# A change to a kernel

A Trainium2 kernel in raw Bass. Each change is traced through the code before it is run; then its result is given, and at the end why.

## The inputs

From the reference program:

~~~python
D_MODEL = 1024
BATCH = 1
SEQ = 256
DEPTH = 1
DEC_BATCH = 1
DEC_SEQ = 64
PAST_LEN = 128
CHUNK = 64
LEFT_CHUNKS = 8
ATT_WINDOW = LEFT_CHUNKS * CHUNK
BAND = ATT_WINDOW + CHUNK
N_HEADS = 16
HEAD_DIM = 64
D_ATT = N_HEADS * HEAD_DIM
MAX_REL = 128
N_REL = 2 * MAX_REL + 1
D_CONV = D_MODEL
CONV_WIDTH = 31
N_EXPERTS = 32
TOP_K = 4
D_EXPERT = D_MODEL
SWIGLU_LIMIT = 7.0
SWIGLU_ALPHA = 1.702
MOE_BLOCK = 128
LN_EPS = 1e-5
NEG_INF = -1e30
DN_ALPHA = (2 * DEPTH) ** 0.25
DN_BETA = (8 * DEPTH) ** -0.25
C_IN = 3 * D_ATT + 2 * D_CONV + 2 * D_MODEL
SPLITS = (D_ATT, 2 * D_ATT, 3 * D_ATT, 3 * D_ATT + D_CONV, 3 * D_ATT + 2 * D_CONV,
          3 * D_ATT + 2 * D_CONV + D_MODEL)
kernel_name = 'streaming_band_attn_conformer_conv_moe'
~~~

The reference program's inputs, by name, type and shape:

~~~text
x_prompt: float32 [1, 256, 1024]
x_sample: float32 [1, 64, 1024]
cache_k: float32 [1, 1, 128, 16, 64]
cache_v: float32 [1, 1, 128, 16, 64]
state_conv: float32 [1, 1, 30, 1024]
w_in: float32 [1, 1024, 7168]
b_in: float32 [1, 7168]
rel_bias: float32 [1, 16, 257]
w_att_o: float32 [1, 1024, 1024]
w_dw: float32 [1, 31, 1024]
b_dw: float32 [1, 1024]
conv_ln_g: float32 [1, 1024]
conv_ln_b: float32 [1, 1024]
w_pw: float32 [1, 1024, 1024]
w_out: float32 [1, 1024, 1024]
b_out: float32 [1, 1024]
ln1_g: float32 [1, 1024]
ln1_b: float32 [1, 1024]
w_router: float32 [1, 1024, 32]
b_router: float32 [1, 32]
w_gate: float32 [1, 32, 1024, 1024]
b_gate: float32 [1, 32, 1024]
w_up: float32 [1, 32, 1024, 1024]
b_up: float32 [1, 32, 1024]
w_down: float32 [1, 32, 1024, 1024]
b_down: float32 [1, 32, 1024]
ln2_g: float32 [1, 1024]
ln2_b: float32 [1, 1024]
~~~

## The kernel

This version passes the check below. Parts that the changes do not touch are left out, as marked.

~~~python
from contextlib import ExitStack
import concourse.bass as bass
from concourse import mybir
ALU = mybir.AluOpType
ACT = mybir.ActivationFunctionType
AXX = mybir.AxisListType.X
F32 = mybir.dt.float32
BF16 = mybir.dt.bfloat16
F16 = mybir.dt.float16
I32 = mybir.dt.int32
U32 = mybir.dt.uint32
P = 128
D = 1024
KC = D // P
NP_, NS_ = 256, 64
T = NP_ + NS_
TT = [(0, 128), (128, 128), (256, 64)]
H, HD = 16, 64
PAIRS = H // 2
PAST = 128
KW = 31
HALO = KW - 1
UEXT = 384
US = HALO + NP_ + HALO
CONVN = NP_ + HALO + NS_
E = 32
TOPK = 4
SLOTS = 32
Q = P // SLOTS
MAXB = T // SLOTS
KTOK_BANK = [3, 4, 5, 7, 3, 4]
STAY = [0, 9, 2, 7, 4, 1, 3, 5, 6]
ROUNDS = [1, 2, 4, 1, 3, 6, 3, 1, 2]
PASS = [31, 23, 11, 17, 26, 27, 12, 13, 28, 18, 8, 19, 30, 25, 16, 29, 14, 22, 21, 10, 15, 24, 20]
NR = len(PASS)
NV = 2 * NR
START = [sum(ROUNDS[:j]) for j in range(len(STAY) + 1)]
MAXREL = 128
NREL = 2 * MAXREL + 1
REV = 384
ALPHA = 2.0 ** 0.25
EPS = 1e-5
LIMIT = 7.0
SW_ALPHA = 1.702
SCALE = HD ** -0.5
NEG = -1e30
def encoder_step(nc, x_prompt, x_sample, cache_k, cache_v, state_conv, w_in, b_in, rel_bias, w_att_o,
# ... lines 48 to 50 left out
    rev_dram = nc.dram_tensor("rev_bias", [H, REV], F32, kind="Internal").ap()
    def rows(ap):
        return ap[0].rearrange("(c p) n -> p c n", p=P)
    w_in_v = rows(w_in).rearrange("p c (b s n) -> p c b s n", s=2, n=512)
    w_pw_v, w_att_v, w_out_v = (rows(w).rearrange("p c (s n) -> p c s n", s=2) for w in (w_pw, w_att_o, w_out))
    wg_v, wu_v, wd_v = (w[0].rearrange("e (p c) n -> e p c n", p=P) for w in (w_gate, w_up, w_down))
# ... lines 57 to 63 left out
    with ctx:
        WB = KC * D
        S0 = 6 * WB
        SB = ctx.enter_context(nc.sbuf_tensor("SB", [P, S0 + 8015], F32))
        PS = ctx.enter_context(nc.psum_tensor("PS", [P, 8, 512], F32))
        def view(off, *dims, rows=P):
            n = 1
            for d in dims:
                n *= d
            ap = SB[0:rows, off:off + n]
            if len(dims) == 2:
                ap = ap.rearrange("p (a b) -> p a b", a=dims[0])
            if len(dims) == 3:
                ap = ap.rearrange("p (a b c) -> p a b c", a=dims[0], b=dims[1])
            return ap
        def view16(off, dt, *dims, rows=P):
            n = 1
            for d in dims:
                n *= d
            ap = SB[0:rows, off:off + (n + 1) // 2].bitcast(dt)
            if len(dims) == 2:
                ap = ap.rearrange("p (a b) -> p a b", a=dims[0])
            if len(dims) == 3:
                ap = ap.rearrange("p (a b c) -> p a b c", a=dims[0], b=dims[1])
            return ap
        wbuf = [view(i * WB, KC, D) for i in range(6)]
        WG, WU, WD = (wbuf[2], wbuf[0]), (wbuf[1], wbuf[5]), (wbuf[4], wbuf[3])
        ring = [view(s * 4096, KC, 512) for s in range(2)]
# ... lines 92 to 108 left out
        vtok = view(3 * WB + 3072, 3, D)
        cv_tok = view(3 * WB + 6144, D)
        ckT = view(3 * WB + 7168, KC, P)
        x1T = view(3 * WB + 3072, KC, T)
        ln1g_half, ln1b_half = (view(3 * WB + 6144 + i * 512, 512) for i in range(2))
        ua = view(4 * WB, KC, T)
        zc = ua
        ga = view(4 * WB + 2560, KC, T)
        gb = view(4 * WB + 5120, KC, T)
        xT = view(5 * WB, KC, T)
        mixT = xT
# ... lines 120 to 140 left out
        ident = view(M0 + 1856, P)
        iota = view(M0 + 1984, E)
        gates = view(M0 + 2016, 3, E)
# ... lines 144 to 161 left out
        wr = view(M0 + 512, KC, E)
        br_bc = view(M0 + 256, E)
# ... lines 164 to 171 left out
        R0 = S0 + 2560
        lg = view(R0, 3, E)
        top8 = view(R0 + 96, 3, 8)
        idx8 = view(R0 + 120, 3, 8).bitcast(U32)
        idxf = view(R0 + 144, 3 * TOPK)
        e4 = view(R0 + 168, 3, 4)
        ssum = view(R0 + 180, 3)
        rs4 = view(R0 + 184, 3)
        ntop = view(R0 + 188, 3)
        term = view(R0 + 192, 3, TOPK, E)
        chosen = view16(R0 + 576, BF16, 3, E)
        sel0 = view(R0 + 2208, 3, SLOTS)
        above_at = view(R0 + 2304, NV, rows=E)
        less = view(R0 + 2352, NV, rows=1)
        later = view(R0 + 2400, NV, rows=1)
# ... lines 187 to 203 left out
        def sem(name):
            if name not in sems:
                sems[name] = ctx.enter_context(nc.semaphore(name))
            return sems[name]
        def apart(eng):
            eng.wait_ge(sem("tables_done"), 1)
        def load_half(eng, buf, src, name, h):
            eng.dma_start(buf[:, 4 * h:4 * h + 4, :], src[:, 4 * h:4 * h + 4, :]).then_inc(sem(f"{name}_{h}"), 16)
        def load_halves(eng, buf, src, name, used=None, count=None):
            for h in range(2):
                if used is not None:
                    eng.wait_ge(sem(used[h]), count)
                load_half(eng, buf, src, name, h)
        def weights(v, e):
            return v[bass.ds(e, 1)].rearrange("a p c n -> p (a c) n")
        def by_chunk(row):
            return row.rearrange("p (b c) -> p c b", c=KC)
        def x_part(tt, half):
            if tt < 2:
                return xs[:, D * tt + 512 * half:D * tt + 512 * half + 512]
            return xs[64 * half:64 * half + 64, 2 * D:2 * D + 512]
        def split(row):
            return row.rearrange("p (q h m) -> p q h m", q=Q, h=2)
        block = ctx.enter_context(nc.Block())
        @block.sync
        def _(sp):
# ... lines 230 to 245 left out
            def group(s, src, user, count):
                sp.wait_ge(sem(user), count)
                sp.dma_start(ring[s], src).then_inc(sem(f"ring{s}"), 16)
# ... lines 249 to 261 left out
            def bias_rows(k):
                return bass.AP(tensor=rev_dram.tensor, offset=k * (H // 2) * REV, ap=[[1, P], [REV, H // 2], [1, 2 * P]])
# ... lines 264 to 269 left out
            sp.wait_ge(sem("v_ready"), 6)
            sp.dma_start(nvp_v, vtok[:, 0:2, :]).then_inc(sem("v_out"), 16)
            sp.dma_start(nvs_v[PAST - NS_:PAST], vtok[0:NS_, 2, :]).then_inc(sem("v_out"), 16)
            sp.wait_ge(sem("ktok_ready"), 6)
            sp.dma_start(nkp_v, ktok[:, 0:2, :]).then_inc(sem("k_out"), 16)
# ... lines 275 to 281 left out
            sp.wait_ge(sem("bias_ready"), 1)
            sp.dma_start(ln1g_bc, ln1_g.broadcast_to([P, D])).then_inc(sem("ln1_in"), 16)
            sp.dma_start(ln1b_bc, ln1_b.broadcast_to([P, D])).then_inc(sem("ln1_in"), 16)
            for half in range(2):
                r, c = slice(64 * half, 64 * half + 64), slice(512 * half, 512 * half + 512)
                sp.dma_start(ln1g_half[r], ln1_g[:, c].broadcast_to([64, 512])).then_inc(sem("ln1_in"), 16)
                sp.dma_start(ln1b_half[r], ln1_b[:, c].broadcast_to([64, 512])).then_inc(sem("ln1_in"), 16)
            sp.dma_start(wr, rows(w_router)).then_inc(sem("wr_in"), 16)
            sp.dma_start(br_bc, b_router.broadcast_to([P, E])).then_inc(sem("wr_in"), 16)
            for s in range(2):
                group(s, w_out_v[:, :, s, :], "ao_mm", 4 * (s + 1))
            sp.wait_ge(sem("k_out"), 32)
            load_half(sp, WU[0], wu_v[0], "wu0", 1)
            load_half(sp, WU[1], wu_v[1], "wu1", 1)
            sp.wait_ge(sem("mix_ready"), KC)
            load_halves(sp, WD[0], wd_v[0], "wd0")
            sp.wait_ge(sem("out_mm"), 3)
            load_halves(sp, WG[1], wg_v[1], "wg1")
            load_half(sp, WU[1], wu_v[1], "wu1", 0)
            sp.wait_ge(sem("v_out"), 32)
            sp.wait_ge(sem("logit_mm"), 2)
            load_halves(sp, WD[1], wd_v[1], "wd1")
            sp.wait_ge(sem("tables_done"), 1)
            def expert(par, after, visit):
                used = sp.value_load(tbl[0:1, after], min_val=1, max_val=200)
                e = sp.value_load(order[0:1, visit], min_val=0, max_val=E - 1)
                load_halves(sp, WG[par], weights(wg_v, e), f"wg{par}", ["gate_half", "gate_done"], used)
                load_halves(sp, WU[par], weights(wu_v, e), f"wu{par}", ["up_half", "up_done"], used)
                load_halves(sp, WD[par], weights(wd_v, e), f"wd{par}", ["down_half", "down_done"], used)
# ... lines 311 to 319 left out
            sp.wait_ge(sem("gate_done"), used)
            sp.dma_start(WG[0][:, 0, :], ln2_g.broadcast_to([P, D])).then_inc(sem("ln2_in"), 16)
            sp.dma_start(WG[0][:, 1, :], ln2_b.broadcast_to([P, D])).then_inc(sem("ln2_in"), 16)
            for half in range(2):
                r = slice(64 * half, 64 * half + 64)
                for k, row in ((5, ln2_g), (6, ln2_b)):
                    sp.dma_start(WG[0][r, k, 0:512].rearrange("p (q m) -> p q m", q=Q),
                                 split(row)[:, :, half, :].broadcast_to([64, Q, P])).then_inc(sem("ln2_in"), 16)
            for tt in range(2):
                sp.wait_ge(sem(f"y{tt}_ready"), 1)
# ... lines 330 to 340 left out
            def link(ins):
                n[0] += 1
                ins.then_inc(sem("pool_chain"), 1)
                pool.wait_ge(sem("pool_chain"), n[0])
# ... lines 345 to 441 left out
        def _(act):
# ... lines 443 to 454 left out
            def tile(i, s, t, dst, func, col):
                act.wait_ge(sem("proj_mm"), i * 8 + (s * 4 + t + 1))
                c = s * 4 + t
                act.activation(dst[:, bass.ds(c, 1), :].rearrange("p a n -> p (a n)"), PS[:, t, 0:T], func,
                               bias=parT[:, bass.ds(col + c, 1)]).then_inc(sem("proj_evac"), 1)
# ... lines 460 to 497 left out
            def exps(j):
                pr = probs[j % 2]
                act.wait_ge(sem("scores_ready"), j + 1)
                k = 6 * (j % 2)
                for a, (o, w) in enumerate([(0, 256), (256, 256), (512, 128), (640, 128), (768, 192)]):
                    ins = act.activation(pr[:, o:o + w], pr[:, o:o + w], ACT.Exp, bias=nmax[:, k + a:k + a + 1],
                                         accum_out=psumr[:, k + a:k + a + 1])
                ins.then_inc(sem("exp_done"), 1)
            def evac_p(j):
                pt = pT[j % 2]
                act.wait_ge(sem("p_mm"), j + 1)
                if j == 0:
                    act.wait_ge(sem("conv_out"), 32)
                act.copy(pt[:, 0:512], PS[:, 3, :])
                act.copy(pt[:, 512:896], PS[:, 4, 0:384])
                act.copy(pt[0:64, 896:1024], PS[0:64, 4, 384:512]).then_inc(sem("pT_ready"), 1)
            def evac_o(j):
                act.wait_ge(sem("o_mm"), j + 1)
                act.copy(oT[:, j, :], PS[:, 5, 0:T]).then_inc(sem("o_ready"), 1)
            for b in range(6):
                tt, half = b // 2, b % 2
                r = TT[tt][1]
                act.wait_ge(sem("ktok_mm"), b + 1)
                act.copy(ktok[0:r, tt, half * 512:half * 512 + 512], PS[0:r, KTOK_BANK[b], :]).then_inc(sem("ktok_ready"), 1)
            exps(0)
            for j in range(PAIRS + 1):
# ... lines 524 to 530 left out
                if j + 1 < PAIRS:
                    exps(j + 1)
            def std1(tt):
                r = P
                act.wait_ge(sem("var1"), tt + 1)
                act.activation(rstd[0:r, tt:tt + 1], mv[0:r, tt, 1:2], ACT.Sqrt, bias=eps_c[0:r]).then_inc(sem("std1"), 1)
            def turned_x1(tt):
                act.wait_ge(sem("x1T_mm"), tt + 1)
                act.copy(x1T[:, :, P * tt:P * tt + P], PS[:, 2 * tt:2 * tt + 2, :].rearrange("p b (c n) -> p (b c) n", c=4))\
                   .then_inc(sem("x1T_a"), 1)
            act.wait_ge(sem("xr_ready"), 3)
            act.copy(xtok[64:128, 2, 0:512], xtok[0:64, 2, 512:D]).then_inc(sem("xr2_ready"), 1)
            act.wait_ge(sem("v_out"), 32)
            std1(0)
            std1(1)
            turned_x1(0)
            turned_x1(1)
            std1(2)
            for tt in range(3):
                act.wait_ge(sem("top_ready"), 1 + tt // 2)
                act.activation(e4[:, tt, :], top8[:, tt, 0:4], ACT.Exp, bias=ntop[:, tt:tt + 1],
                               accum_out=ssum[:, tt:tt + 1]).then_inc(sem("e4_ready"), 1)
            act.wait_ge(sem("rankT_mm"), 1)
            act.copy(rankT, PS[0:E, 5, 0:T]).then_inc(sem("rankT_ready"), 1)
            act.wait_ge(sem("tables_done"), 1)
            total = act.value_load(tbl[0:1, NV:NV + 1], min_val=1, max_val=200)
            with act.Fori(0, total) as i:
# ... lines 558 to 560 left out
                act.wait_ge(sem("down_done"), i + 1)
                act.copy(ysb, PS[:, 2, 256:512]).then_inc(sem("y_sb"), 1)
            for tt in range(3):
                act.wait_ge(sem("var2"), tt + 1)
# ... lines 565 to 570 left out
        def _(dve):
            n = [0]
            def link(ins):
                n[0] += 1
                ins.then_inc(sem("dve_chain"), 1)
                dve.wait_ge(sem("dve_chain"), n[0])
# ... lines 577 to 616 left out
            def over_chunks(ap, n):
                return ap.rearrange("p (a n) -> p a n", a=1).broadcast_to([P, KC, n])
# ... lines 619 to 623 left out
            def values(s, tt):
                dve.wait_ge(sem("v_mm"), [(0, 0), (0, 1), (0, 2), (1, 0), (1, 1)].index((s, tt)) + 1)
                for s in range(2) if tt == 2 else [s]:
                    c = slice(512 * s, 512 * s + 512)
                    r = slice(0, P) if tt < 2 else slice(64 * s, 64 * s + 64)
                    dve.tensor_tensor(vtok[0:TT[tt][1], tt, c], PS[r, 2 * s + tt if tt < 2 else 6, :], bv_bc[r, c], ALU.add)\
                       .then_inc(sem("v_ready"), 1)
# ... lines 631 to 640 left out
            def bias_cols(ap, b0, w):
                top = 2 * P - 1 - b0
                return ap[:, :, top:top - w:-1] if top >= w else ap[:, :, top::-1]
            def score(j):
                pr, rb = probs[j % 2], relb[j // 4]
                k, h0 = 6 * (j % 2), 2 * j % 8
                if j % 4 == 0:
                    dve.wait_ge(sem(f"relb{j // 4}_in"), 16)
                    link(dve.memset(rb[0:64, :, 0:64], NEG))
                dve.wait_ge(sem("score_mm"), j + 1)
                for o, w, c, b0 in [(0, 256, 0, 0), (512, 128, 256, 128)]:
                    dve.scalar_tensor_tensor(
                        pr[:, o:o + 2 * w].rearrange("p (h k) -> p h k", h=2), PS[:, 0:2, c:c + w], SCALE,
                        bias_cols(rb[:, h0:h0 + 2, :], b0, w), ALU.mult, ALU.add)
                for h in range(2):
                    r = slice(64 * h, 64 * h + 64)
                    ins = dve.scalar_tensor_tensor(
                        pr[r, 768:960].rearrange("p (h k) -> p h k", h=1), PS[r, 2, 0:192].rearrange("p (h k) -> p h k", h=1), SCALE,
                        bias_cols(rb[r, h0 + h:h0 + h + 1, :], 64 * h, 192), ALU.mult, ALU.add)
                link(ins)
                for a, (o, n, w) in enumerate([(0, 2, 256), (512, 2, 128), (768, 1, 192)]):
                    ins = dve.tensor_reduce(nmax[:, k + 2 * a:k + 2 * a + n],
                                            pr[:, o:o + n * w].rearrange("p (h k) -> p h k", h=n),
                                            AXX, ALU.max, negate=True)
                ins.then_inc(sem("scores_ready"), 1)
            def normalise(j):
                pr = probs[j % 2]
                k = 6 * (j % 2)
                dve.wait_ge(sem("exp_done"), j + 1)
                link(dve.reciprocal(rsum[:, k:k + 5], psumr[:, k:k + 5]))
                for a, (o, n, w) in enumerate([(0, 2, 256), (512, 2, 128), (768, 1, 192)]):
                    v = pr[:, o:o + n * w].rearrange("p (h k) -> p h k", h=n)
                    ins = dve.tensor_tensor(v, v, rsum[:, k + 2 * a:k + 2 * a + n].rearrange("p (h a) -> p h a", a=1)
                                            .broadcast_to([P, n, w]), ALU.mult)
                ins.then_inc(sem("probs_ready"), 1)
            score(0)
            for j in range(PAIRS):
# ... lines 678 to 681 left out
                    score(j + 1)
                dve.wait_ge(sem("pw_mm"), j + 1)
                dve.tensor_tensor(mixT[:, j, :], PS[:, 6 + j % 2, 0:T], gb[:, j, :], ALU.mult).then_inc(sem("pw_evac"), 1)
            for t in range(KC):
                dve.wait_ge(sem("ao_mm"), t + 1)
                ins = dve.tensor_tensor(ga[:, t, :], PS[:, t % 4, 0:T], ga[:, t, :], ALU.mult)
                link(ins)
                dve.tensor_tensor(mixT[:, t, :], mixT[:, t, :], ga[:, t, :], ALU.add).then_inc(sem("mix_ready"), 1)
            dve.wait_ge(sem("xr_ready"), 3)
            dve.wait_ge(sem("xr2_ready"), 1)
            def unit(tt, n):
                dve.wait_ge(sem("std1"), tt + 1)
                link(dve.reciprocal(rstd[:, tt:tt + 1], rstd[:, tt:tt + 1]))
            def norm1(tt):
                v = xtok[:, tt, :]
                w = v.rearrange("p (s n) -> p s n", s=2)
                dve.wait_ge(sem("out_mm"), tt + 1)
                dve.tensor_tensor(w, w, PS[:, 2 * tt:2 * tt + 2, :], ALU.add).then_inc(sem("x1_pre"), 1)
                dve.wait_ge(sem("x1_pre"), tt + 1)
                for s in range(2):
                    ins = dve.bn_stats(stats[:, tt, 6 * s:6 * s + 6], v[:, 512 * s:512 * s + 512])
                link(ins)
                dve.bn_aggr(mv[:, tt, :], stats[:, tt, :]).then_inc(sem("var1"), 1)
                dve.wait_ge(sem("var1"), tt + 1)
                dve.wait_ge(sem("ln1_in"), 96)
                dve.scalar_tensor_tensor(v, v, mv[:, tt, 0:1], ln1g_bc, ALU.subtract, ALU.mult)
                unit(tt, P)
                dve.scalar_tensor_tensor(xs[:, D * tt:D * tt + D], v, rstd[:, tt:tt + 1], ln1b_bc, ALU.mult, ALU.add)\
                   .then_inc(sem("x1_ready"), 1)
            def halves_aggregated(done):
                link(dve.tensor_copy(stats[0:64, 2, 6:12], stats[64:128, 2, 0:6]))
                link(dve.bn_aggr(mv[0:64, 2, :], stats[0:64, 2, :]))
                dve.tensor_copy(mv[64:128, 2, :], mv[0:64, 2, :]).then_inc(sem(done), 1)
                dve.wait_ge(sem(done), 3)
            def norm1_small():
                v = xtok[:, 2, 0:512]
                dve.wait_ge(sem("out_mm"), 3)
                dve.tensor_tensor(v, v, PS[:, 4, :], ALU.add).then_inc(sem("x1_pre"), 1)
                dve.wait_ge(sem("x1_pre"), 3)
                link(dve.bn_stats(stats[:, 2, 0:6], v))
                halves_aggregated("var1")
                dve.scalar_tensor_tensor(v, v, mv[:, 2, 0:1], ln1g_half, ALU.subtract, ALU.mult)
                unit(2, P)
                dve.scalar_tensor_tensor(xs[:, 2 * D:2560], v, rstd[:, 2:3], ln1b_half, ALU.mult, ALU.add).then_inc(sem("x1_ready"), 1)
            for tt in range(2):
                norm1(tt)
            norm1_small()
            dve.wait_ge(sem("x1_ready"), 3)
            dve.wait_ge(sem("wr_in"), 32)
            def largest(tiles, bank):
                n = tiles.stop - tiles.start
                link(dve.tensor_tensor(lg[:, tiles, :], PS[:, bank, 0:n * E].rearrange("p (t e) -> p t e", t=n),
                                       br_bc.rearrange("p (a e) -> p a e", a=1).broadcast_to([P, n, E]), ALU.add))
                for tt in range(tiles.start, tiles.stop):
                    ins = dve.max(top8[:, tt, :], lg[:, tt, :])
                link(ins)
                dve.tensor_scalar(ntop[:, tiles], top8[:, tiles, 0], -1.0, None, ALU.mult).then_inc(sem("top_ready"), 1)
            def shares(tiles):
                n = tiles.stop - tiles.start
                for tt in range(tiles.start, tiles.stop):
                    ins = dve.max_index(idx8[:, tt, :], top8[:, tt, :], lg[:, tt, :])
                link(ins)
                at = slice(TOPK * tiles.start, TOPK * tiles.stop)
                link(dve.tensor_copy(idxf[:, at].rearrange("p (t k) -> p t k", t=n), idx8[:, tiles, 0:TOPK]))
                def by_expert(v):
                    return v.rearrange("p (k a) -> p k a", a=1).broadcast_to([P, n * TOPK, E])
                terms = term[:, tiles, :, :].rearrange("p t k e -> p (t k) e")
                link(dve.tensor_tensor(terms, iota.rearrange("p (a e) -> p a e", a=1).broadcast_to([P, n * TOPK, E]),
                                       by_expert(idxf[:, at]), ALU.is_equal))
                dve.wait_ge(sem("e4_ready"), tiles.stop)
                link(dve.reciprocal(rs4[:, tiles], ssum[:, tiles]))
                link(dve.tensor_tensor(e4[:, tiles, :], e4[:, tiles, :],
                                       rs4[:, tiles].rearrange("p (t a) -> p t a", a=1).broadcast_to([P, n, TOPK]), ALU.mult))
                link(dve.tensor_tensor(terms, terms, by_expert(e4[:, tiles, :].rearrange("p t k -> p (t k)")), ALU.mult))
                link(dve.tensor_tensor(term[:, tiles, 0:2, :], term[:, tiles, 0:2, :], term[:, tiles, 2:4, :], ALU.add))
                link(dve.tensor_tensor(gates[:, tiles, :], term[:, tiles, 0, :], term[:, tiles, 1, :], ALU.add))
                dve.tensor_scalar(chosen[:, tiles, :], gates[:, tiles, :], 0.0, None, ALU.is_gt).then_inc(sem("chosen_ready"), 1)
            dve.wait_ge(sem("v_out"), 32)
            dve.wait_ge(sem("x1T_mm"), 3)
            for half in range(2):
                ins = dve.tensor_copy(x1T[:, 4 * half:4 * half + 4, NP_:T], PS[:, 4 + 3 * half, 0:256].rearrange("p (c n) -> p c n", c=4))
            ins.then_inc(sem("x1T_d"), 1)
            dve.wait_ge(sem("logit_mm"), 1)
            largest(slice(0, 2), 5)
            shares(slice(0, 2))
            link(dve.tensor_copy(tie, iota[0:E, 0:E]))
            link(dve.memset(tie[:, 0:1], -1e6))
            link(dve.memset(tie[:, 1:2], 1e6))
            link(dve.memset(one_r, 1.0))
            link(dve.memset(starts, 0.0))
            dve.wait_ge(sem("logit_mm"), 2)
            largest(slice(2, 3), 6)
            shares(slice(2, 3))
            dve.wait_ge(sem("rank_mm"), 1)
            dve.wait_ge(sem("chosen_ready"), 2)
            link(dve.tensor_tensor(rank, PS[:, 7, 0:3 * E].rearrange("p (t e) -> p t e", t=3), chosen, ALU.mult))
            dve.tensor_scalar(rank, rank, -1.0, None, ALU.add).then_inc(sem("rank_ready"), 1)
            total_row = PS[0:E, 7, 3 * E:4 * E]
            dve.scalar_tensor_tensor(key, total_row, 64.0, tie, ALU.mult, ALU.subtract)
# ... lines 781 to 787 left out
            link(dve.tensor_reduce(above, key, AXX, ALU.add))
            dve.wait_ge(sem("plan_ready"), 1)
            dve.tensor_scalar(at_visit, above_at, above, None, ALU.is_equal).then_inc(sem("at_visit_ready"), 1)
            dve.wait_ge(sem("order_mm"), 1)
            link(dve.tensor_scalar(groups, PS[0:1, 6, 64:64 + NV], 1.0, None, ALU.max))
            link(dve.tensor_tensor_scan(starts[:, 1:NV + 1], one_r, groups, 0.0, ALU.mult, ALU.add))
            dve.tensor_copy(order, PS[0:1, 6, 0:NV])
# ... lines 795 to 802 left out
            def turn_x():
                dve.transpose(xg, by_chunk(PS[:, 3, 0:256])).then_inc(sem("xg_ready"), 1)
            dve.wait_ge(sem("gath_mm"), 2)
            turn_x()
            dve.wait_ge(sem("gT_mm"), 1)
            dve.tensor_copy(scat, PS[:, 4, 0:T]).then_inc(sem("scat_ready"), 1)
            dve.tensor_scalar(yacc[:, 0:2 * D], xs[:, 0:2 * D], ALPHA, None, ALU.mult)
            for half in range(2):
# ... lines 811 to 815 left out
            def add_tile(i, tt):
                dve.wait_ge(sem("comb_mm"), i * 3 + (tt + 1))
                if tt < 2:
                    y = yacc[:, D * tt:D * tt + D].rearrange("p (q n) -> p q n", q=Q)
                    ps = PS[:, 4:8, 0:256]
                else:
                    y = yacc[:, 2 * D:2 * D + 512].rearrange("p (q m) -> p q m", q=Q)
                    ps = PS[:, 4:8, 0:P]
                dve.scalar_tensor_tensor(y, ps, gcol[:, tt:tt + 1], y, ALU.mult, ALU.add).then_inc(sem("yadd"), 1)
# ... lines 825 to 852 left out
                    dve.tensor_scalar(scat, PS[:, 0, 0:T], slotcol[:, bass.ds(done + b, 1)], None, ALU.is_equal).then_inc(sem("scat_ready"), 1)
                    dve.wait_ge(sem("gcol_set"), i + 1)
            total = dve.value_load(tbl[0:1, NV:NV + 1], min_val=1, max_val=200)
            def var2(tt):
                dve.wait_ge(sem("yadd"), total * 3 + (4 + tt))
                for s in range(2):
                    ins = dve.bn_stats(stats[:, tt, 6 * s:6 * s + 6], yacc[:, D * tt + 512 * s:D * tt + 512 * s + 512])
                link(ins)
                dve.bn_aggr(mv[:, tt, :], stats[:, tt, :]).then_inc(sem("var2"), 1)
                dve.wait_ge(sem("var2"), tt + 1)
            def scaled2(tt):
                dve.scalar_tensor_tensor(WG[0][:, 2 + tt, :], yacc[:, D * tt:D * tt + D], mv[:, tt, 0:1], WG[0][:, 0, :],
                                         ALU.subtract, ALU.mult).then_inc(sem("scaled2"), 1)
            def rstd2(tt):
                dve.wait_ge(sem("std2"), tt + 1)
                dve.reciprocal(rstd[:, tt:tt + 1], rstd[:, tt:tt + 1]).then_inc(sem("rstd2"), 1)
# ... lines 869 to 893 left out
        def _(pe):
            def tr(out, in_):
                k = in_.shape[0]
                return pe.transpose(out, in_, ident[0:k, 0:k])
# ... lines 898 to 907 left out
            def channels(s, wait_bank):
                for t in range(4):
                    wait_bank(t)
                    for c in range(KC):
                        ins = pe.matmul(PS[:, t, 0:T], ring[s][:, c, P * t:P * t + P], xT[:, c, :],
                                        start=(c == 0), stop=(c == KC - 1))
                    ins.then_inc(sem("proj_mm"), 1)
            def proj(i):
                for s in range(2):
                    pe.wait_ge(sem(f"ring{s}"), i * 16 + 16)
                    channels(s, lambda t: pe.wait_ge(sem("proj_evac"), i * 8 + (4 * s + t + 1)))
# ... lines 919 to 965 left out
            def values(s, tt):
                t0, r = TT[tt]
                for c in range(KC):
                    if tt < 2:
                        ins = pe.matmul(PS[:, 2 * s + tt, :], xT[:, c, t0:t0 + r], ring[s][:, c, :],
                                        start=(c == 0), stop=(c == KC - 1))
                    else:
                        for s in range(2):
                            ins = pe.matmul(PS[64 * s:64 * s + 64, 6, :], xT[:, c, t0:t0 + r], ring[s][:, c, :],
                                            start=(c == 0), stop=(c == KC - 1))
                ins.then_inc(sem("v_mm"), 1)
# ... lines 977 to 1001 left out
            def pointwise(j, part):
                s, t = j // 4, j % 4
                if part == 0:
                    if t == 0:
                        pe.wait_ge(sem(f"ring{s}"), 16 * 8)
                    if j >= 2:
                        pe.wait_ge(sem("pw_evac"), j - 1)
                for c in range(4 * part, 4 * part + 4):
                    ins = pe.matmul(PS[:, 6 + j % 2, 0:T], ring[s][:, c, P * t:P * t + P], zc[:, c, :],
                                    start=(c == 0), stop=(c == KC - 1))
                if part == 1:
                    ins.then_inc(sem("pw_mm"), 1)
# ... lines 1014 to 1074 left out
            for t in range(KC):
                s = t // 4
                if t % 4 == 0:
                    pe.wait_ge(sem(f"ring{s}"), 16 * 9)
                if t >= 4:
                    pe.wait_ge(sem("mix_ready"), t - 3)
                for c in range(KC):
                    ins = pe.matmul(PS[:, t % 4, 0:T], ring[s][:, c, P * (t % 4):P * (t % 4) + P], oT[:, c, :],
                                    start=(c == 0), stop=(c == KC - 1))
                ins.then_inc(sem("ao_mm"), 1)
            pe.wait_ge(sem("pw_evac"), PAIRS)
            pe.wait_ge(sem("mix_ready"), KC)
            for s in range(2):
                pe.wait_ge(sem(f"ring{s}"), 16 * 10)
                for tt in range(2):
                    for c in range(KC):
                        ins = pe.matmul(PS[:, 2 * tt + s, :], mixT[:, c, P * tt:P * tt + P], ring[s][:, c, :],
                                        start=(c == 0), stop=(c == KC - 1))
                    if s == 1:
                        ins.then_inc(sem("out_mm"), 1)
            for c in range(KC):
                for s in range(2):
                    ins = pe.matmul(PS[64 * s:64 * s + 64, 4, :], mixT[:, c, NP_:T], ring[s][:, c, :], start=(c == 0), stop=(c == KC - 1))
            ins.then_inc(sem("out_mm"), 1)
            def turn_x1(tt):
                r = TT[tt][1]
                pe.wait_ge(sem("x1_ready"), tt + 1)
                for c in range(KC):
                    src = x_part(tt, c // 4)[:, P * (c % 4):P * (c % 4) + P]
                    o = 64 * (c // 4) if tt == 2 else 0
                    out = PS[:, 2 * tt + c // 4, P * (c % 4):P * (c % 4) + P] if tt < 2 else PS[:, 4 + 3 * (c // 4), 64 * (c % 4):64 * (c % 4) + 64]
                    ins = pe.transpose(out, src, ident[o:o + r, o:o + r])
                ins.then_inc(sem("x1T_mm"), 1)
            def logits(tt):
                t0, r = TT[tt]
                for c in range(KC):
                    for o in range(0, P, r):
                        ins = pe.matmul(PS[o:o + r, 5 + tt // 2, E * (tt % 2):E * (tt % 2) + E], x1T[:, c, t0:t0 + r], wr[:, c, :],
                                        start=(c == 0), stop=(c == KC - 1))
                return ins
            turn_x1(0)
            turn_x1(1)
            pe.wait_ge(sem("wr_in"), 32)
            pe.wait_ge(sem("x1T_a"), 1)
            logits(0)
            turn_x1(2)
            pe.wait_ge(sem("x1T_a"), 2)
            logits(1).then_inc(sem("logit_mm"), 1)
            pe.wait_ge(sem("x1T_d"), 1)
            logits(2).then_inc(sem("logit_mm"), 1)
            pe.wait_ge(sem("tri_ready"), 2)
            pe.wait_ge(sem("chosen_ready"), 1)
            def ranked(out, tt):
                m = TT[tt][1]
                for s in range(tt + 1):
                    r = TT[s][1]
                    for o in range(0, P, m):
                        w = ones16[0:r, 0:m] if s < tt else tri[0:r, 0:m]
                        ins = pe.matmul(out[o:o + m], w, chosen[0:r, s, :], start=(s == 0), stop=(s == tt))
                return ins
            for tt in range(2):
                ranked(PS[:, 7, E * tt:E * tt + E], tt)
            pe.wait_ge(sem("chosen_ready"), 2)
            ranked(PS[:, 7, 2 * E:3 * E], 2)
            for s, (_, r) in enumerate(TT):
                ins = pe.matmul(PS[:, 7, 3 * E:4 * E], ones16[0:r], chosen[0:r, s, :], start=(s == 0), stop=(s == 2))
            ins.then_inc(sem("rank_mm"), 1)
            pe.wait_ge(sem("rank_ready"), 1)
            for tt, (t0, r) in enumerate(TT):
                ins = tr(PS[0:E, 5, t0:t0 + r], rank[0:r, tt, :])
            ins.then_inc(sem("rankT_mm"), 1)
            for tt, (t0, r) in enumerate(TT):
                for q in range(Q):
                    ins = pe.matmul(PS[32 * q:32 * q + 32, 4, t0:t0 + r], gates[0:r, tt, :], ident[0:r, 0:r], start=True, stop=True)
            ins.then_inc(sem("gT_mm"), 1)
            pe.wait_ge(sem("at_visit_ready"), 1)
            pe.matmul(PS[0:1, 6, 0:NV], cols[:, 2:3], at_visit, start=True, stop=True)
            pe.matmul(PS[0:1, 6, 64:64 + NV], cols[:, 1:2], at_visit, start=True, stop=False)
            pe.matmul(PS[0:1, 6, 64:64 + NV], ident[0:1, 0:1], less, start=False, stop=True)
            pe.matmul(PS[0:1, 6, 128:128 + NV], cols[:, 1:2], at_visit, start=True, stop=False)
            pe.matmul(PS[0:1, 6, 128:128 + NV], ident[0:1, 0:1], later, start=False, stop=True).then_inc(sem("order_mm"), 1)
            def gather(sel):
                for tt in range(3):
                    for q in range(Q):
                        k = slice(256 * (q % 2), 256 * (q % 2) + 256)
                        r = slice(0, P) if tt < 2 else slice(64 * (q // 2), 64 * (q // 2) + 64)
                        ins = pe.matmul(PS[32 * q:32 * q + 32, 3, 0:256], sel[r, tt, :], x_part(tt, q // 2)[:, k],
                                        start=(tt == 0), stop=(tt == 2))
                ins.then_inc(sem("gath_mm"), 1)
            def gate_or_up(bank, buf, loaded, count, which, half, done, hot_count=None):
                for c in range(KC):
                    if c % 4 == 0:
                        pe.wait_ge(sem(f"{loaded}_{c // 4}"), count)
                    if c == 4 and hot_count is not None:
                        pe.wait_ge(sem("hot_ready"), hot_count)
                    for q in range(Q):
                        ins = pe.matmul(PS[32 * q:32 * q + 32, bank, 0:256], xg[:, c, :],
                                        buf[:, c, 256 * q:256 * q + 256], start=(c == 0), stop=False)
                    if c == KC // 2 - 1:
                        ins.then_inc(sem(half), 1)
                for q in range(Q):
                    ins = pe.matmul(PS[32 * q:32 * q + 32, bank, 0:256], hot[:, 0:1].broadcast_to([96, SLOTS]), bias[which][:, q, :],
                                    start=False, stop=True)
                ins.then_inc(sem(done), 1)
            def combine(i, tt, bank=4):
                for h in range(2 if tt == 2 else 1):
                    for q in range(Q):
                        r = slice(32 * q, 32 * q + 32)
                        if tt < 2:
                            ins = pe.matmul(PS[:, bank + q, 0:256], scat[r, P * tt:P * tt + P], ysb[r, :], start=True, stop=True)
                        else:
                            ins = pe.matmul(PS[64 * h:64 * h + 64, bank + q, 0:P], scat[r, NP_:T], ysb[r, P * h:P * h + P],
                                            start=True, stop=True)
                ins.then_inc(sem("comb_mm"), 1)
            pe.wait_ge(sem("sel0_ready"), 1)
            gather(sel0)
            pe.wait_ge(sem("tables_done"), 1)
            pe.wait_ge(sem("bias_ready"), 1)
            pe.wait_ge(sem("bdown_in"), 64)
            pe.wait_ge(sem("rankT_ready"), 1)
            with pe.Fori(0, NR) as q:
# ... lines 1196 to 1198 left out
                for par in range(2):
                    loaded = held if par == 0 else q * 16 + 16
                    with pe.Fori(starts[par], starts[par + 1]) as i:
                        pe.wait_ge(sem("xg_ready"), i + 1)
                        pe.wait_ge(sem("gsig"), i + 1)
                        pe.wait_ge(sem("scat_ready"), i + 1)
                        gate_or_up(0, WG[par], f"wg{par}", loaded, 0, "gate_half", "gate_done", i * 2 + 2)
                        pe.wait_ge(sem("y_sb"), i + 1)
                        pe.wait_ge(sem("yadd"), i * 3 + 3)
                        combine(i, 0)
                        pe.wait_ge(sem("hT_ready"), i + 1)
                        gate_or_up(1, WU[par], f"wu{par}", loaded, 1, "up_half", "up_done")
# ... lines 1211 to 1214 left out
                        pe.wait_ge(sem("gsig"), i + 2)
                        pe.matmul(PS[:, 0, 0:T], hot16[:, 0:1].broadcast_to([E, P]), rankT, start=True, stop=True).then_inc(sem("bc_mm"), 1)
                        pe.wait_ge(sem("yadd"), i * 3 + 5)
                        combine(i, 2)
# ... lines 1219 to 1229 left out
            pe.wait_ge(sem("y_sb"), total + 1)
            pe.wait_ge(sem("scat_ready"), total + 1)
            pe.wait_ge(sem("yadd"), total * 3 + 3)
            combine(total, 0)
# ... lines 1234 to 1238 left out
_INS = ["x_prompt", "x_sample", "cache_k", "cache_v", "state_conv", "w_in", "b_in", "rel_bias", "w_att_o",
        "w_dw", "b_dw", "conv_ln_g", "conv_ln_b", "w_pw", "w_out", "b_out", "ln1_g", "ln1_b", "w_router",
        "b_router", "w_gate", "b_gate", "w_up", "b_up", "w_down", "b_down", "ln2_g", "ln2_b"]
_OUTS = [(1, 256, 1024), (1, 64, 1024), (1, 1, 256, 16, 64), (1, 1, 256, 16, 64), (1, 1, 30, 1024),
         (1, 1, 128, 16, 64), (1, 1, 128, 16, 64), (1, 1, 30, 1024)]
def kernel(**inputs):
# ... lines 1245 to 1251 left out
    for name in _INS:
        a = _np.ascontiguousarray(inputs[name])
        arrays[f"in_{name}_dram"] = a
        args.append(nc.dram_tensor(f"in_{name}_dram", a.shape, _mybir.dt.from_np(a.dtype), kind="ExternalInput").ap())
    for i, shape in enumerate(_OUTS):
        args.append(nc.dram_tensor(f"out_{i}_dram", shape, _mybir.dt.float32, kind="ExternalOutput").ap())
# ... lines 1258 to 1261 left out
~~~

## The check

Each version is built for the chip and then run in the instruction-level simulator with its race detector on. The run must end, and the outputs must be finite and agree with the reference within bounds. A version can fail by a data race, a semaphore race, a deadlock, NaN or inf, wrong values, a read of memory that it has not written, or a refusal by the build. The simulator fills memory that was never written with NaN and refuses most reads of bytes that still belong to an earlier tile. The race detector takes semaphore waits and drains, with what follows from them, as order. Queue order serves between TensorE's matmuls and transposes, except in the row-tile case below; on another engine it does not order a compute instruction's write after an earlier compute instruction's read, whatever the distance. It also counts as data races, when nothing orders them, two engines on one PSUM bank and 32-partition quadrant, reads included; two matmuls from different row tiles of one tiling mode into one bank and quadrant; and two Pool instructions in which different Q7 cores both read or both write the same 16 partitions, the cores being counted from each operand's start partition. A wait on an engine's compute instruction covers its earlier compute instructions. Most reads of SBUF or PSUM bytes last written under another tensor's name are refused, padding included.

## Change 1, to the kernel above

~~~diff
--- before.py
+++ after.py
@@ -109,8 +109,10 @@
         vtok = view(3 * WB + 3072, 3, D)
         cv_tok = view(3 * WB + 6144, D)
         ckT = view(3 * WB + 7168, KC, P)
-        x1T = view(3 * WB + 3072, KC, T)
-        ln1g_half, ln1b_half = (view(3 * WB + 6144 + i * 512, 512) for i in range(2))
+        mixo = view(3 * WB + 3072, KC, T)
+        x1T = view(3 * WB + 5632, KC, T)
+        ln1g_half = view(3 * WB + 2 * D + 512, 512)
+        ln1b_half = view(S0 + 2 * D, 512)
         ua = view(4 * WB, KC, T)
         zc = ua
         ga = view(4 * WB + 2560, KC, T)
@@ -180,6 +182,7 @@
         ntop = view(R0 + 188, 3)
         term = view(R0 + 192, 3, TOPK, E)
         chosen = view16(R0 + 576, BF16, 3, E)
+        pick = view(R0 + 640, 2, E)
         sel0 = view(R0 + 2208, 3, SLOTS)
         above_at = view(R0 + 2304, NV, rows=E)
         less = view(R0 + 2352, NV, rows=1)
@@ -282,6 +285,7 @@
             sp.wait_ge(sem("bias_ready"), 1)
             sp.dma_start(ln1g_bc, ln1_g.broadcast_to([P, D])).then_inc(sem("ln1_in"), 16)
             sp.dma_start(ln1b_bc, ln1_b.broadcast_to([P, D])).then_inc(sem("ln1_in"), 16)
+            sp.wait_ge(sem("xr2_ready"), 1)
             for half in range(2):
                 r, c = slice(64 * half, 64 * half + 64), slice(512 * half, 512 * half + 512)
                 sp.dma_start(ln1g_half[r], ln1_g[:, c].broadcast_to([64, 512])).then_inc(sem("ln1_in"), 16)
@@ -295,11 +299,11 @@
             load_half(sp, WU[1], wu_v[1], "wu1", 1)
             sp.wait_ge(sem("mix_ready"), KC)
             load_halves(sp, WD[0], wd_v[0], "wd0")
+            load_half(sp, WU[1], wu_v[1], "wu1", 0)
             sp.wait_ge(sem("out_mm"), 3)
             load_halves(sp, WG[1], wg_v[1], "wg1")
-            load_half(sp, WU[1], wu_v[1], "wu1", 0)
             sp.wait_ge(sem("v_out"), 32)
-            sp.wait_ge(sem("logit_mm"), 2)
+            sp.wait_ge(sem("logit_mm"), 3)
             load_halves(sp, WD[1], wd_v[1], "wd1")
             sp.wait_ge(sem("tables_done"), 1)
             def expert(par, after, visit):
@@ -541,13 +545,16 @@
             act.wait_ge(sem("xr_ready"), 3)
             act.copy(xtok[64:128, 2, 0:512], xtok[0:64, 2, 512:D]).then_inc(sem("xr2_ready"), 1)
             act.wait_ge(sem("v_out"), 32)
-            std1(0)
-            std1(1)
-            turned_x1(0)
-            turned_x1(1)
+            for tt in range(2):
+                std1(tt)
+                turned_x1(tt)
             std1(2)
+            act.wait_ge(sem("x1T_mm"), 3)
+            for half in range(2):
+                ins = act.copy(x1T[:, 4 * half:4 * half + 4, NP_:T], PS[:, 4 + 3 * half, 0:256].rearrange("p (c n) -> p c n", c=4))
+            ins.then_inc(sem("x1T_a"), 1)
             for tt in range(3):
-                act.wait_ge(sem("top_ready"), 1 + tt // 2)
+                act.wait_ge(sem("top_ready"), tt + 1)
                 act.activation(e4[:, tt, :], top8[:, tt, 0:4], ACT.Exp, bias=ntop[:, tt:tt + 1],
                                accum_out=ssum[:, tt:tt + 1]).then_inc(sem("e4_ready"), 1)
             act.wait_ge(sem("rankT_mm"), 1)
@@ -682,11 +689,12 @@
                     score(j + 1)
                 dve.wait_ge(sem("pw_mm"), j + 1)
                 dve.tensor_tensor(mixT[:, j, :], PS[:, 6 + j % 2, 0:T], gb[:, j, :], ALU.mult).then_inc(sem("pw_evac"), 1)
+            dve.wait_ge(sem("v_out"), 32)
             for t in range(KC):
                 dve.wait_ge(sem("ao_mm"), t + 1)
                 ins = dve.tensor_tensor(ga[:, t, :], PS[:, t % 4, 0:T], ga[:, t, :], ALU.mult)
                 link(ins)
-                dve.tensor_tensor(mixT[:, t, :], mixT[:, t, :], ga[:, t, :], ALU.add).then_inc(sem("mix_ready"), 1)
+                dve.tensor_tensor(mixo[:, t, :], mixT[:, t, :], ga[:, t, :], ALU.add).then_inc(sem("mix_ready"), 1)
             dve.wait_ge(sem("xr_ready"), 3)
             dve.wait_ge(sem("xr2_ready"), 1)
             def unit(tt, n):
@@ -723,57 +731,38 @@
                 dve.scalar_tensor_tensor(v, v, mv[:, 2, 0:1], ln1g_half, ALU.subtract, ALU.mult)
                 unit(2, P)
                 dve.scalar_tensor_tensor(xs[:, 2 * D:2560], v, rstd[:, 2:3], ln1b_half, ALU.mult, ALU.add).then_inc(sem("x1_ready"), 1)
+            def picked(tt):
+                dve.wait_ge(sem("logit_mm"), tt + 1)
+                link(dve.tensor_tensor(lg[:, tt, :], PS[:, 5 + tt // 2, E * (tt % 2):E * (tt % 2) + E], br_bc, ALU.add))
+                link(dve.max(top8[:, tt, :], lg[:, tt, :]))
+                dve.tensor_scalar(ntop[:, tt:tt + 1], top8[:, tt, 0:1], -1.0, None, ALU.mult).then_inc(sem("top_ready"), 1)
+                link(dve.max_index(idx8[:, tt, :], top8[:, tt, :], lg[:, tt, :]))
+                at = slice(TOPK * tt, TOPK * tt + TOPK)
+                link(dve.tensor_copy(idxf[:, at], idx8[:, tt, 0:TOPK]))
+                link(dve.tensor_tensor(term[:, tt, :, :], iota.rearrange("p (a e) -> p a e", a=1).broadcast_to([P, TOPK, E]),
+                                       idxf[:, at].rearrange("p (k a) -> p k a", a=1).broadcast_to([P, TOPK, E]), ALU.is_equal))
+                link(dve.tensor_tensor(pick, term[:, tt, 0:2, :], term[:, tt, 2:4, :], ALU.add))
+                dve.tensor_tensor(chosen[:, tt, :], pick[:, 0, :], pick[:, 1, :], ALU.add).then_inc(sem("chosen_ready"), 1)
+                dve.wait_ge(sem("chosen_ready"), tt + 1)
             for tt in range(2):
                 norm1(tt)
-            norm1_small()
-            dve.wait_ge(sem("x1_ready"), 3)
+            dve.wait_ge(sem("x1_ready"), 2)
             dve.wait_ge(sem("wr_in"), 32)
-            def largest(tiles, bank):
-                n = tiles.stop - tiles.start
-                link(dve.tensor_tensor(lg[:, tiles, :], PS[:, bank, 0:n * E].rearrange("p (t e) -> p t e", t=n),
-                                       br_bc.rearrange("p (a e) -> p a e", a=1).broadcast_to([P, n, E]), ALU.add))
-                for tt in range(tiles.start, tiles.stop):
-                    ins = dve.max(top8[:, tt, :], lg[:, tt, :])
-                link(ins)
-                dve.tensor_scalar(ntop[:, tiles], top8[:, tiles, 0], -1.0, None, ALU.mult).then_inc(sem("top_ready"), 1)
-            def shares(tiles):
-                n = tiles.stop - tiles.start
-                for tt in range(tiles.start, tiles.stop):
-                    ins = dve.max_index(idx8[:, tt, :], top8[:, tt, :], lg[:, tt, :])
-                link(ins)
-                at = slice(TOPK * tiles.start, TOPK * tiles.stop)
-                link(dve.tensor_copy(idxf[:, at].rearrange("p (t k) -> p t k", t=n), idx8[:, tiles, 0:TOPK]))
-                def by_expert(v):
-                    return v.rearrange("p (k a) -> p k a", a=1).broadcast_to([P, n * TOPK, E])
-                terms = term[:, tiles, :, :].rearrange("p t k e -> p (t k) e")
-                link(dve.tensor_tensor(terms, iota.rearrange("p (a e) -> p a e", a=1).broadcast_to([P, n * TOPK, E]),
-                                       by_expert(idxf[:, at]), ALU.is_equal))
-                dve.wait_ge(sem("e4_ready"), tiles.stop)
-                link(dve.reciprocal(rs4[:, tiles], ssum[:, tiles]))
-                link(dve.tensor_tensor(e4[:, tiles, :], e4[:, tiles, :],
-                                       rs4[:, tiles].rearrange("p (t a) -> p t a", a=1).broadcast_to([P, n, TOPK]), ALU.mult))
-                link(dve.tensor_tensor(terms, terms, by_expert(e4[:, tiles, :].rearrange("p t k -> p (t k)")), ALU.mult))
-                link(dve.tensor_tensor(term[:, tiles, 0:2, :], term[:, tiles, 0:2, :], term[:, tiles, 2:4, :], ALU.add))
-                link(dve.tensor_tensor(gates[:, tiles, :], term[:, tiles, 0, :], term[:, tiles, 1, :], ALU.add))
-                dve.tensor_scalar(chosen[:, tiles, :], gates[:, tiles, :], 0.0, None, ALU.is_gt).then_inc(sem("chosen_ready"), 1)
-            dve.wait_ge(sem("v_out"), 32)
-            dve.wait_ge(sem("x1T_mm"), 3)
-            for half in range(2):
-                ins = dve.tensor_copy(x1T[:, 4 * half:4 * half + 4, NP_:T], PS[:, 4 + 3 * half, 0:256].rearrange("p (c n) -> p c n", c=4))
-            ins.then_inc(sem("x1T_d"), 1)
-            dve.wait_ge(sem("logit_mm"), 1)
-            largest(slice(0, 2), 5)
-            shares(slice(0, 2))
+            picked(0)
             link(dve.tensor_copy(tie, iota[0:E, 0:E]))
             link(dve.memset(tie[:, 0:1], -1e6))
             link(dve.memset(tie[:, 1:2], 1e6))
             link(dve.memset(one_r, 1.0))
             link(dve.memset(starts, 0.0))
-            dve.wait_ge(sem("logit_mm"), 2)
-            largest(slice(2, 3), 6)
-            shares(slice(2, 3))
+            norm1_small()
+            picked(1)
+            picked(2)
+            dve.wait_ge(sem("e4_ready"), 3)
+            link(dve.reciprocal(rs4, ssum))
+            link(dve.tensor_tensor(e4, e4, rs4.rearrange("p (t a) -> p t a", a=1).broadcast_to([P, 3, TOPK]), ALU.mult))
+            terms = term.rearrange("p t k e -> p (t k) e")
+            link(dve.tensor_tensor(terms, terms, e4.rearrange("p t (k a) -> p (t k) a", a=1).broadcast_to([P, 3 * TOPK, E]), ALU.mult))
             dve.wait_ge(sem("rank_mm"), 1)
-            dve.wait_ge(sem("chosen_ready"), 2)
             link(dve.tensor_tensor(rank, PS[:, 7, 0:3 * E].rearrange("p (t e) -> p t e", t=3), chosen, ALU.mult))
             dve.tensor_scalar(rank, rank, -1.0, None, ALU.add).then_inc(sem("rank_ready"), 1)
             total_row = PS[0:E, 7, 3 * E:4 * E]
@@ -788,6 +777,8 @@
             link(dve.tensor_reduce(above, key, AXX, ALU.add))
             dve.wait_ge(sem("plan_ready"), 1)
             dve.tensor_scalar(at_visit, above_at, above, None, ALU.is_equal).then_inc(sem("at_visit_ready"), 1)
+            link(dve.tensor_tensor(term[:, :, 0:2, :], term[:, :, 0:2, :], term[:, :, 2:4, :], ALU.add))
+            dve.tensor_tensor(gates, term[:, :, 0, :], term[:, :, 1, :], ALU.add).then_inc(sem("gates_ready"), 1)
             dve.wait_ge(sem("order_mm"), 1)
             link(dve.tensor_scalar(groups, PS[0:1, 6, 64:64 + NV], 1.0, None, ALU.max))
             link(dve.tensor_tensor_scan(starts[:, 1:NV + 1], one_r, groups, 0.0, ALU.mult, ALU.add))
@@ -1088,14 +1079,15 @@
                 pe.wait_ge(sem(f"ring{s}"), 16 * 10)
                 for tt in range(2):
                     for c in range(KC):
-                        ins = pe.matmul(PS[:, 2 * tt + s, :], mixT[:, c, P * tt:P * tt + P], ring[s][:, c, :],
+                        ins = pe.matmul(PS[:, 2 * tt + s, :], mixo[:, c, P * tt:P * tt + P], ring[s][:, c, :],
                                         start=(c == 0), stop=(c == KC - 1))
                     if s == 1:
                         ins.then_inc(sem("out_mm"), 1)
-            for c in range(KC):
-                for s in range(2):
-                    ins = pe.matmul(PS[64 * s:64 * s + 64, 4, :], mixT[:, c, NP_:T], ring[s][:, c, :], start=(c == 0), stop=(c == KC - 1))
-            ins.then_inc(sem("out_mm"), 1)
+            def out_small(c0, c1):
+                for c in range(c0, c1):
+                    for s in range(2):
+                        ins = pe.matmul(PS[64 * s:64 * s + 64, 4, :], mixo[:, c, NP_:T], ring[s][:, c, :], start=(c == 0), stop=(c == KC - 1))
+                return ins
             def turn_x1(tt):
                 r = TT[tt][1]
                 pe.wait_ge(sem("x1_ready"), tt + 1)
@@ -1113,17 +1105,18 @@
                                         start=(c == 0), stop=(c == KC - 1))
                 return ins
             turn_x1(0)
-            turn_x1(1)
+            out_small(0, 2)
             pe.wait_ge(sem("wr_in"), 32)
             pe.wait_ge(sem("x1T_a"), 1)
-            logits(0)
-            turn_x1(2)
+            logits(0).then_inc(sem("logit_mm"), 1)
+            out_small(2, KC).then_inc(sem("out_mm"), 1)
+            turn_x1(1)
             pe.wait_ge(sem("x1T_a"), 2)
             logits(1).then_inc(sem("logit_mm"), 1)
-            pe.wait_ge(sem("x1T_d"), 1)
+            turn_x1(2)
+            pe.wait_ge(sem("x1T_a"), 3)
             logits(2).then_inc(sem("logit_mm"), 1)
             pe.wait_ge(sem("tri_ready"), 2)
-            pe.wait_ge(sem("chosen_ready"), 1)
             def ranked(out, tt):
                 m = TT[tt][1]
                 for s in range(tt + 1):
@@ -1132,10 +1125,9 @@
                         w = ones16[0:r, 0:m] if s < tt else tri[0:r, 0:m]
                         ins = pe.matmul(out[o:o + m], w, chosen[0:r, s, :], start=(s == 0), stop=(s == tt))
                 return ins
-            for tt in range(2):
+            for tt in range(3):
+                pe.wait_ge(sem("chosen_ready"), tt + 1)
                 ranked(PS[:, 7, E * tt:E * tt + E], tt)
-            pe.wait_ge(sem("chosen_ready"), 2)
-            ranked(PS[:, 7, 2 * E:3 * E], 2)
             for s, (_, r) in enumerate(TT):
                 ins = pe.matmul(PS[:, 7, 3 * E:4 * E], ones16[0:r], chosen[0:r, s, :], start=(s == 0), stop=(s == 2))
             ins.then_inc(sem("rank_mm"), 1)
@@ -1143,10 +1135,6 @@
             for tt, (t0, r) in enumerate(TT):
                 ins = tr(PS[0:E, 5, t0:t0 + r], rank[0:r, tt, :])
             ins.then_inc(sem("rankT_mm"), 1)
-            for tt, (t0, r) in enumerate(TT):
-                for q in range(Q):
-                    ins = pe.matmul(PS[32 * q:32 * q + 32, 4, t0:t0 + r], gates[0:r, tt, :], ident[0:r, 0:r], start=True, stop=True)
-            ins.then_inc(sem("gT_mm"), 1)
             pe.wait_ge(sem("at_visit_ready"), 1)
             pe.matmul(PS[0:1, 6, 0:NV], cols[:, 2:3], at_visit, start=True, stop=True)
             pe.matmul(PS[0:1, 6, 64:64 + NV], cols[:, 1:2], at_visit, start=True, stop=False)
@@ -1188,6 +1176,11 @@
                 ins.then_inc(sem("comb_mm"), 1)
             pe.wait_ge(sem("sel0_ready"), 1)
             gather(sel0)
+            pe.wait_ge(sem("gates_ready"), 1)
+            for tt, (t0, r) in enumerate(TT):
+                for q in range(Q):
+                    ins = pe.matmul(PS[32 * q:32 * q + 32, 4, t0:t0 + r], gates[0:r, tt, :], ident[0:r, 0:r], start=True, stop=True)
+            ins.then_inc(sem("gT_mm"), 1)
             pe.wait_ge(sem("tables_done"), 1)
             pe.wait_ge(sem("bias_ready"), 1)
             pe.wait_ge(sem("bdown_in"), 64)
@@ -1201,9 +1194,9 @@
                     with pe.Fori(starts[par], starts[par + 1]) as i:
                         pe.wait_ge(sem("xg_ready"), i + 1)
                         pe.wait_ge(sem("gsig"), i + 1)
-                        pe.wait_ge(sem("scat_ready"), i + 1)
                         gate_or_up(0, WG[par], f"wg{par}", loaded, 0, "gate_half", "gate_done", i * 2 + 2)
                         pe.wait_ge(sem("y_sb"), i + 1)
+                        pe.wait_ge(sem("scat_ready"), i + 1)
                         pe.wait_ge(sem("yadd"), i * 3 + 3)
                         combine(i, 0)
                         pe.wait_ge(sem("hT_ready"), i + 1)
~~~

### Trace

1. The diff, in order:
   - Views: `mixo` at 3WB+3072, `x1T` moved to 3WB+5632, `ln1g_half` to 3WB+2560, `ln1b_half` to S0+2048; new `pick` at R0+640.
   - SP: waits `xr2_ready` before the half-row loads; `wu1` half 0 moves before `out_mm` 3; `logit_mm` bound 2 becomes 3.
   - ACT: std and turned copies interleave; tile 2's turned copy moves here from DVE (banks 4 and 7); `top_ready` is waited per tile.
   - DVE: `v_out` wait moved up; sum goes to `mixo`; `largest`/`shares` become `picked(tt)`; `norm1_small` comes after `picked(0)`; gates are computed late with `gates_ready`.
   - PE: reads `mixo`; `out_small` is split around `logits(0)`; `logits(0)` increments `logit_mm`; ranks per tile; the gates block moves after `gather(sel0)`; `scat_ready` is waited later.

2. Wbuf 3 addresses, WB = 8192. `mixo` spans 3072..5632, `x1T` 5632..8192, so they are disjoint. `mixo` lies on `vtok` (3072..6144). Before its first write DVE has `dve.wait_ge(sem("v_out"), 32)` and `ao_mm` 1, and the ao matmuls follow attention on PE. `x1T` lies on the tail of `vtok`, on `cv_tok` and on `ckT`. ACT writes it after `v_out` 32 and `x1T_mm` 1, a PE increment later than every attention matmul. These overlaps are ordered.

3. `ln1g_half` is at 2560..3072 of the buffer and `ln1b_half` at S0+2048..2560. The views of `xtok`, `xs` and `oT` are among the left-out lines. The offsets fit `xtok[:, 2, 512:D]` and `xs[:, 2*D:2560]`. On that reading, the ACT copy that increments `xr2_ready` is the last reader of the former, and `norm1_small` reads the latter element for element in the instruction that overwrites it. Whether another tensor still lives there cannot be told from the printed lines. `ln1_in` still sums to 6 × 16 = 96.

4. Does the earlier `wu1` half 0 load (5WB..5WB+4096) hit a reader? PE now reads `mixo` rather than `mixT`. The last DVE read of `mixT` is the instruction that brings `mix_ready` to 8, and SP waits for KC = 8. PE's projection reads of `xT` are older still. No remaining printed reader is found.

5. WG[1] is the ring. The SP load waits `out_mm` 3, and the third increment now comes from `out_small(2, KC)`, the ring's last reader. WD[1] waits `logit_mm` 3, raised after `logits(2)`, so `x1T`, `mixo` and `ln1g_half` are finished with. The counts agree: three logits calls, three increments.

6. The PE and DVE sequence is checked for a cycle. PE: `turn_x1(0)` needs `x1_ready` 1 from `norm1(0)`, needing `out_mm` 1. ACT's `std1(0)` needs `var1` 1, then `turned_x1(0)` gives `x1T_a` 1. PE then does `logits(0)`, `out_small`, and `turn_x1(1)` on `x1_ready` 2. DVE's `picked(0)` needs `logit_mm` 1, and `norm1_small` needs `out_mm` 3; both are already issued without needing DVE beyond `norm1(1)`. `std1(2)` on ACT needs `var1` 3, which `norm1_small` raises after `picked(0)`. No cycle appears.

7. The split group in bank 4: `out_small(0, 2)` starts c = 0 in rows 0..63 and 64..127. `logits(0)` then goes to bank 5, and c = 2..7 continue in bank 4. Start flags clear only their own bank by the Trainium skill's PSUM page, so the partial sum in bank 4 survives. `turn_x1(1)` writes banks 2 and 3, whose DVE read in `norm1(1)` precedes `x1_ready` 2.

8. Bank 5. The address is `PS[o:o + r, 5 + tt // 2, E * (tt % 2):...]`: tile 0 gives bank 5 columns 0..31, tile 1 gives bank 5 columns 32..63, tile 2 gives bank 6. Formerly DVE read bank 5 only after `logits(1)` had raised `logit_mm`. Now `picked(0)` waits `logit_mm` 1, raised by `logits(0)`, and reads `PS[:, 5, 0:32]` on all four quadrants. Is that read ordered against `logits(1)`, which writes all 128 partitions of bank 5?

9. PE's waits between `logits(0)` and `logits(1)` are `x1_ready` 2 (inside `turn_x1(1)`) and `x1T_a` 2. `x1_ready` 2 is incremented by the last instruction of `norm1(1)`, and DVE runs `norm1(1)` before `picked(0)`; it says nothing of the later read. `x1T_a` 2 comes from ACT's `turned_x1(1)`, which rests on `var1` 2 and `x1T_mm` 2, both prior to or independent of `picked(0)`. The `top_ready` that `picked(0)` raises is awaited by ACT only after `turned_x1(1)`, `std1(2)` and the tile 2 copy. No edge therefore leads from the DVE read of bank 5 to `logits(1)`.

10. The reverse order is tested too: the read needs only `logit_mm` 1, and `logits(1)` raises it to 2, so the read is not held behind that write. The columns are disjoint, but the Trainium skill's PSUM page puts the collision at bank × 32-partition quadrant, whatever the bytes. A TensorE write and a VectorE read in one quadrant of bank 5 stand unordered. All the deciding lines are printed.

11. The other PSUM places. Bank 6 is read by `picked(2)` after `logit_mm` 3, and the next PE write there waits for `at_visit_ready`. Bank 7: ACT's copy of transposes ends before `x1T_a` 3, which PE awaits before ranking; the ranks are read only after `rank_mm`. The bank 5 rank transpose waits `rank_ready`, after `picked(1)`. Bank 4: `turn_x1(2)` waits `x1_ready` 3, after the DVE read of the `out_small` result, and the gates matmuls follow ACT's copy through `x1T_a` 3.

12. `picked` internals: `pick` spans R0+640..704, past `chosen` (576..624); other views in the gap are left out. Its reuse for the next tile is closed by `dve.wait_ge(sem("chosen_ready"), tt + 1)`. `max_index` reads `top8` and `lg` behind links. `gates` is formed from `term` after a link, and PE waits `gates_ready`. The sum of four one-hot rows is 0 or 1, exact in bf16.

13. Weighing: addresses, counts and the wait graph hold as far as printed. The one fault found is certain in the order relation on every schedule: DVE's read in `picked(0)` against PE's `logits(1)` in bank 5. The hidden occupants around S0+2048 could only add another fault, such as a race. The forecast is that the race detector reports a PSUM bank conflict between these two.

Verdict before the run: it fails with a data race (chance of passing: 4 in 100).

### Result

The version failed with a data race.

~~~text
PsumBankConflict: PSUM bank conflict (core 0): PE WRITE(PS) and the earlier DVE READ(PS) both use PSUM bank 5, partitions 0-31, and nothing orders them: the earlier instruction is DVE instruction #420 and engine PE is only synchronized with DVE instructions through #419.
Prior Instruction I-2432 : DVE TensorTensor wait:S[logit_mm]>=1 out=[dt.float32@SB_set+51712:[[57167, 128], [1, 32]]] in=[dt.float32@PS_set+2560:[[4096, 128], [1, 32]], dt.float32@SB_set+54528:[[57167, 128], [1, 32]]] op=AluOpType.add  update:S[dve_chain]++1
Current Instruction I-3682 :  PE Matmult wait:S[x1T_a]>=2 out=[dt.float32@PS_set+2592:[[4096, 128], [1, 32]]] in=[dt.float32@SB_set+54784:[[57167, 128], [1, 32]], dt.float32@SB_set+30336:[[57167, 128], [1, 128]]] start_tensor_calc=True stop_tensor_calc=False tile_size=(128, 128) tile_position=(0, 0) 
~~~

## Trying a fix

Steps 8 to 10 found it: I-2432 is `picked(0)` reading bank 5, I-3682 the first `logits(1)` matmul, unordered past #419. PE must await `top_ready` 1. The moved `scat_ready` wait likely exposes bank 0 likewise: `gate_or_up(0, ...)` may overtake DVE's `scat` read, so it returns.

~~~diff
--- before.py
+++ after.py
@@ -1113,4 +1113,5 @@
             turn_x1(1)
             pe.wait_ge(sem("x1T_a"), 2)
+            pe.wait_ge(sem("top_ready"), 1)
             logits(1).then_inc(sem("logit_mm"), 1)
             turn_x1(2)
@@ -1195,7 +1196,7 @@
                         pe.wait_ge(sem("xg_ready"), i + 1)
                         pe.wait_ge(sem("gsig"), i + 1)
+                        pe.wait_ge(sem("scat_ready"), i + 1)
                         gate_or_up(0, WG[par], f"wg{par}", loaded, 0, "gate_half", "gate_done", i * 2 + 2)
                         pe.wait_ge(sem("y_sb"), i + 1)
-                        pe.wait_ge(sem("scat_ready"), i + 1)
                         pe.wait_ge(sem("yadd"), i * 3 + 3)
                         combine(i, 0)
~~~

`top_ready` 1 follows the bank 5 read in `picked(0)`, which needs only `logits(0)` and `norm1(1)`, so no cycle arises. Its second increment follows `logit_mm` 2, hence the new wait is for 1. The restored `scat_ready` wait keeps its count and restores the order in the loop. The remaining risk is a second fault hidden behind the first, such as an occupant of `pick`'s bytes among the left-out views. Chance of passing: 80 in 100.

The patched version passed the check.

The run confirms that the wait for `top_ready` 1 orders the bank 5 pair; it was not run on a chip. `logits(1)` now also waits for `picked(0)`'s `max` and `ntop`. The `scat_ready` hunk takes back part of the change on a guess at left-out lines, and no run tested it alone. "must await" is too strong: separate banks would serve. "needs only `logits(0)` and `norm1(1)`" omits `wr_in` 32, which PE awaits earlier.

## Why change 1 failed

The Trainium skill's PSUM page and the check give the deciding rule: two engines on one PSUM bank and 32-partition quadrant need an order, even in disjoint columns. Before the change, `logit_mm` 1 was raised only after `logits(1)`, so DVE's first read of the logits in bank 5 came after both tiles' matmuls.

On a chip an actual overlap would raise `PSUM_COLLISION` and could return wrong logits, by the skill page. Whether the two instructions overlap there is not run.

The trace in hindsight. The forecast was right, and steps 8 to 10 decided it. The trace left one change unexamined: step 1 lists the later `scat_ready` wait, and no step asks whether `gate_or_up(0, ...)` may then write bank 0 before DVE's `scat` instruction has read `PS[:, 0, 0:T]`. The patched version restores that wait, so its run does not show the later place to be safe or unsafe, and the lines that would settle it are partly left out. Step 3 rested on left-out views of `xtok`, `xs` and `oT`, and step 12 on left-out neighbours of `pick`. The patched version keeps those placements unchanged, so the check found no fault in them. It likewise supports steps 6 and 7 on the wait cycle and the split group in bank 4. The second race that step 13 thought possible around S0+2048 did not appear.

To carry over. When one wait over several tiles is split into a wait per tile, check whether the early read still shares a PSUM bank and quadrant with the next tile's matmul, and list the producer's waits between the two; disjoint columns do not help.
